# A change to a kernel

A Trainium2 kernel in raw Bass. Each change is traced through the code before it is run; then its result is given, and at the end why.

## The inputs

From the reference program:

~~~python
D_MODEL = 1024
BATCH = 1
SEQ = 512
DEPTH = 1
GM_WIDTH = D_MODEL // 2
GM_GROUPS = 8
GM_CHUNK = 128
DIL_PAIRS = ((128, 1), (512, 4), (2048, 16))
N_DIL = len(DIL_PAIRS)
HEADS_PER_GROUP = 8
HEAD_DIM = 64
ATT_WIDTH = HEADS_PER_GROUP * HEAD_DIM
N_ATT_HEADS = N_DIL * HEADS_PER_GROUP
ATT_BLOCK = 128
NEG_INF = -1e30
REL_BUCKETS = 32
REL_MAX_EXACT = 16
REL_MAX_DIST = 2048
N_EXPERTS = 32
TOP_K = 4
D_EXPERT = D_MODEL
SWIGLU_LIMIT = 7.0
SWIGLU_ALPHA = 1.702
MOE_BLOCK = 128
DN_ALPHA = (2 * DEPTH) ** 0.25
DN_BETA = (8 * DEPTH) ** -0.25
LN_EPS = 1e-5
UV_COLS = 2 * GM_WIDTH
QKV_COLS = N_DIL * 3 * ATT_WIDTH
GATE_COLS = 2 * D_MODEL
IN_COLS = UV_COLS + QKV_COLS + GATE_COLS
_first_inputs = first_inputs
_narrow_inputs = first_inputs
GRID_W = 64
CTX_LEN = 256
M_HEADS = 4
M_DH = 128
M_W = M_HEADS * M_DH
M_CHUNK = 128
CONV_W = 3
N_GATES = 4 * M_HEADS
A_HEADS = 8
A_KV = 2
A_REP = A_HEADS // A_KV
A_DH = 64
A_W = A_HEADS * A_DH
A_KVW = A_KV * A_DH
Q_BLOCK = 128
def setup_inputs(seed=0):
    out = dict(first_inputs(seed))
    for name, value in second_inputs(seed + 1).items():
        if name != "x":
            out[name + "_2"] = value
    return out
def setup_inputs(seed=0):
    import zlib
    import numpy as np
    out = dict(_drawn_inputs(seed))
    spreads = {}
    factors = {'conv_b_2': 64.0, 'mh_norm_w_2': 3.776}
    for name, (base, spread) in spreads.items():
        noise = np.random.default_rng([zlib.crc32(name.encode()), seed]).standard_normal(out[name].shape)
        drawn = base * np.exp(spread * noise) if base else spread * noise
        out[name] = __import__('jax').numpy.asarray(drawn.astype(out[name].dtype))
    for name, factor in factors.items():
        out[name] = (out[name] * factor).astype(out[name].dtype)
    return out
~~~

## The kernel

This version passes the check below. Parts that the changes do not touch are left out, as marked.

~~~python
from contextlib import ExitStack
import numpy as np
import concourse.bass as bass
from concourse import mybir
ALU = mybir.AluOpType
ACT = mybir.ActivationFunctionType
F32 = mybir.dt.float32
I32 = mybir.dt.int32
U32 = mybir.dt.uint32
AX_X = mybir.AxisListType.X
P = 128
T = 512
NT = T // P
D = 1024
KD = D // P
W = 512
HALVES = D // W
ALPHA = 2.0 ** 0.25
# ... lines 19 to 34 left out
MH, MD = 4, 128
PH, NK, PK = 8, 128, 16
PAIRS = PH * PK
NRING = 10
# ... lines 39 to 46 left out
def build(nc, A, K, out, dram):
    with ExitStack() as ctx:
# ... lines 49 to 52 left out
        mod = sb("mod", [P, 6 * D])
        x = sb("x", [P, NT, D])
        ps = ctx.enter_context(nc.psum_tensor("ps", [P, 8, W], F32))
# ... lines 56 to 58 left out
        with ExitStack() as early:
            wt = sb("wt", [P, NUNIT, 2, D], c=early)
            s_w = [nc.alloc_semaphore(f"e_w{u}") for u in range(NUNIT)]
# ... lines 62 to 68 left out
                hT = sb("hT", [P, KD, T], c=first)
# ... lines 70 to 76 left out
        mix = sb("mix", [P, NT, D])
        uv = sb("uv", [P, NRING, 2, D])
        with ExitStack() as second:
# ... lines 80 to 85 left out
            S = dict(ct=parts[0], va=parts[1].rearrange("p (t h c) -> p t h c", t=NA, h=MH), ko=parts[2],
# ... lines 87 to 96 left out
def first_mix(nc, A, K, dram, ident, tri, mod, x, ps, yT, hT, qkv, ring, mT, gB, s_wb):
# ... lines 98 to 117 left out
    with ExitStack() as ctx:
        def sb(name, shape, dt=F32):
            return ctx.enter_context(nc.sbuf_tensor(name, shape, dt))
        def sem(name):
            return take(nc, "f_" + name)
        with ExitStack() as ctx2:
# ... lines 124 to 170 left out
            s_part = sem("part")
# ... lines 172 to 187 left out
            s_hT = sem("hT")
# ... lines 189 to 199 left out
            s_sc = sem("sc")
# ... lines 201 to 234 left out
            with nc.Block() as block:
# ... lines 236 to 260 left out
                    def weights(n):
                        name = names[n]
                        if n >= NB:
                            sp.wait_ge(s_full, 4 * (n - NB + 1))
                        if name[:2] == "wa":
                            src = A["w_branch_a"].rearrange("(k p) n -> p k n", p=P)[:, :, int(name[2]) * W:(int(name[2]) + 1) * W]
                        else:
                            j = 11 + 2 * (name[1] == "b") + int(name[2]) if name[0] == "g" else n
                            src = A["w_in_units"][j].rearrange("p (k w) -> p k w", k=KD)
                        sp.dma_start(ring[:, n % NB, 0:src.shape[1]], src).then_inc(s_landed[n % NB], 16)
# ... lines 271 to 360 left out
                def _(pe):
# ... lines 362 to 393 left out
                    def project(m):
# ... lines 395 to 404 left out
                        for k in range(kt):
# ... lines 406 to 416 left out
                            else:
                                lhs, rhs = hT[:, k, j * P:(j + 1) * P], w
# ... lines 419 to 502 left out
                def _(act):
                    def root(n):
                        act.wait_ge(s_var, n)
                        act.activation(sd, sd, ACT.Sqrt).then_inc(s_sd, 1)
# ... lines 507 to 581 left out
                def _(dve):
                    count = [0]
                    def link(ins):
                        count[0] += 1
                        ins.then_inc(s_dve, 1)
                        dve.wait_ge(s_dve, count[0])
# ... lines 588 to 595 left out
                    def normalise(dst, src, t):
                        link(dve.tensor_scalar(dst, src, mv[:, t, 0:1], rstd[:, t:t + 1], ALU.subtract, ALU.mult))
# ... lines 598 to 748 left out
def first_merge(nc, A, K, dram, ident, tri, mod, x, ps, yT, hT, ring, mT, gB, blocks, pos, w4, wt, s_w, s_wb):
    PAD = 16
    with ExitStack() as ctx:
        def sb(name, shape, dt=F32):
            return ctx.enter_context(nc.sbuf_tensor("g_" + name, shape, dt))
        def sem(name):
            return take(nc, "g_" + name)
# ... lines 756 to 774 left out
        mv = small[:, 0:8].rearrange("p (t a) -> p t a", t=NT)
        st = small[:, 8:20].rearrange("p (a b) -> p a b", a=2)
        rstd = small[:, 20:24]
# ... lines 778 to 782 left out
        s_const, s_back, s_full, s_gate, s_branch, s_mix = (sem(n) for n in ("const", "back", "full", "gate", "branch", "mix"))
        s_dve, s_var, s_sd, s_h2, s_turn, s_h2T = (sem(n) for n in ("dve", "var", "sd", "h2", "turn", "h2T"))
        s_lg, s_ex, s_exp, s_mask, s_rank, s_pos, s_rows = (sem(n) for n in ("lg", "ex", "exp", "mask", "rank", "pos", "rows"))
        with nc.Block() as block:
# ... lines 787 to 867 left out
            def _(act):
                def root(n):
                    t = n // 2
                    act.wait_ge(s_var, n + 1)
                    act.activation(sd[:, t:t + 1], sd[:, t:t + 1], ACT.Sqrt).then_inc(s_sd, 1)
# ... lines 873 to 889 left out
            def _(dve):
                count = [0]
                def link(ins):
                    count[0] += 1
                    ins.then_inc(s_dve, 1)
                    dve.wait_ge(s_dve, count[0])
# ... lines 896 to 917 left out
                def choose(t):
                    dve.wait_ge(s_lg, t + 1)
                    link(dve.tensor_tensor(lg[:, t, :], ps[:, 2 * t, 0:NE], br[:, :], ALU.add))
                    link(dve.max(v8[:, t, :], lg[:, t, :]))
                    link(dve.max_index(i8[:, t, :], v8[:, t, :], lg[:, t, :]))
                    link(dve.tensor_copy(i8f[:, t, :], i8[:, t, :]))
                    link(dve.tensor_tensor(oh[:, t], iot[:, 0:NE].unsqueeze(1).broadcast_to([P, TOPK, NE]),
                                           i8f[:, t, 0:TOPK].unsqueeze(2).broadcast_to([P, TOPK, NE]), ALU.is_equal))
                    dve.tensor_reduce(mask[:, t, :], oh[:, t].rearrange("p k e -> p e k"), AX_X, ALU.add).then_inc(s_mask, 1)
# ... lines 927 to 972 left out
def experts(nc, A, K, dram, ident, ps, blocks, wt, s_w):
    with ExitStack() as ctx:
        def sb(name, shape, dt=F32):
            return ctx.enter_context(nc.sbuf_tensor("e_" + name, shape, dt))
        def sem(name):
            return take(nc, "e_" + name)
# ... lines 979 to 988 left out
        G, U, Y, XT, AT = range(5)
# ... lines 990 to 994 left out
        s_at, s_aT, s_y, s_out, s_dve, s_go = (sem(n) for n in ("at", "aTs", "y", "out", "dve", "go"))
# ... lines 996 to 998 left out
        with nc.Block() as block:
# ... lines 1000 to 1140 left out
            def _(dve):
                def body(i, first):
                    count = [0]
                    def link(ins):
                        count[0] += 1
                        ins.then_inc(s_dve, 1)
                        dve.wait_ge(s_dve, i * CHAIN + count[0])
# ... lines 1148 to 1173 left out
                def scaled(i):
                    dve.wait_ge(s_mm[11], i * 2 + 4)
                    dve.wait_ge(s_out, i * 32 + 32)
                    dve.tensor_tensor(yb[:, :], ps[:, Y, :], bias[:, 3, :], ALU.add).then_inc(s_y, 1)
# ... lines 1178 to 1187 left out
def second_project(nc, A, K, dram, ident, mod, x, ps, S, mix, pos, w4):
# ... lines 1189 to 1205 left out
    with ExitStack() as ctx:
        def sb(name, shape, dt=F32):
            return ctx.enter_context(nc.sbuf_tensor("p_" + name, shape, dt))
        def sem(name):
            return take(nc, "p_" + name)
        ring = sb("ring", [P, NSLOT, KD, W])
        hT = sb("hT", [P, KD, T])
# ... lines 1213 to 1223 left out
        mv = small[:, 0:8].rearrange("p (t a) -> p t a", t=NT)
        st = small[:, 8:20].rearrange("p (a b) -> p a b", a=2)
        rstd = small[:, 20:24]
# ... lines 1227 to 1231 left out
        s_h, s_ht, s_hT, s_full, s_free = sem("h"), sem("ht"), sem("hT"), sem("full"), sem("free")
        s_bg = sem("bg")
        s_dve, s_zp, s_conv, s_ct, s_kt, s_kc = sem("dve"), sem("zp"), sem("conv"), sem("ct"), sem("kt"), sem("kc")
        with nc.Block() as block:
            @block.sync
            def _(sp):
# ... lines 1238 to 1240 left out
                def weights(n):
                    (c0, width), slot = units[n]
                    sp.dma_start(ring[:, slot, :, 0:width], A["w_in_2"].rearrange("(k p) n -> p k n", p=P)[:, :, c0:c0 + width]
                                 ).then_inc(s_landed[slot], 16)
# ... lines 1245 to 1280 left out
            def _(pe):
# ... lines 1282 to 1291 left out
                def project(m):
                    n, kind, j, a = outputs[m]
                    (_, width), slot = units[n]
                    pe.wait_ge(s_landed[slot], 16 * seen[n])
                    if m >= NBANK:
                        pe.wait_ge(s_free, m - NBANK + 1)
                    for k in range(KD):
                        if kind == "z":
                            lhs = ring[:, slot, k, j * P:(j + 1) * P]
                            rhs = hTc[:, k, :] if a else hT[:, k, :]
                        else:
                            at = (hTc, j - NT) if j >= NT else (hT, j)
                            lhs, rhs = at[0][:, k, at[1] * P:(at[1] + 1) * P], ring[:, slot, k, 0:width]
                        last = nc.tensor.matmul(ps[:, m % NBANK, 0:rhs.shape[1]], lhs, rhs, start=(k == 0), stop=(k == KD - 1))
                    last.then_inc(s_full, 1)
# ... lines 1307 to 1334 left out
            def _(act):
                def scaled(t):
                    act.wait_ge(s_y[t], 16 * TOPK)
                    for k in range(TOPK):
                        last = act.activation(y[t % 2][:, k, :], y[t % 2][:, k, :], ACT.Copy, scale=w4[:, t, k:k + 1])
                    last.then_inc(s_sc, 1)
                def root(t):
                    act.wait_ge(s_var, t + 1)
                    act.activation(sd[:, t:t + 1], sd[:, t:t + 1], ACT.Sqrt).then_inc(s_sd, 1)
# ... lines 1344 to 1412 left out
            def _(dve):
                count = [0]
                def link(ins):
                    count[0] += 1
                    ins.then_inc(s_dve, 1)
                    dve.wait_ge(s_dve, count[0])
                def combined(t):
# ... lines 1420 to 1439 left out
                    dve.tensor_tensor(h[:, t % 2], h[:, t % 2], mod[:, 0:D], ALU.add).then_inc(s_h, 1)
                dve.wait_ge(s_modc, 16)
                dve.wait_ge(s_cx, 16)
                for i in range(NTC):
                    link(dve.tensor_tensor(h[:, i], h[:, i], modc[:, D:2 * D], ALU.mult))
                    dve.tensor_tensor(h[:, i], h[:, i], modc[:, 0:D], ALU.add).then_inc(s_h, 1)
# ... lines 1446 to 1460 left out
def second_heads(nc, A, K, dram, ident, tri, mod, ps, S, mix, s_wout):
    AHEADS, AKV, REP = 8, 2, 4
# ... lines 1463 to 1466 left out
    with ExitStack() as ctx:
        def sb(name, shape, dt=F32):
            return ctx.enter_context(nc.sbuf_tensor("h_" + name, shape, dt))
        def sem(name):
            return take(nc, "h_" + name)
        ct = S["ct"].rearrange("p (f t) -> p f t", f=8)
        zr, va, kt, om = S["zr"], S["va"], S["kt"], S["om"]
# ... lines 1474 to 1492 left out
        mh = sb("mh", [P, MH * MD])
        st = sb("st", [P, NT, MH, 6])
        mv = sb("mv", [P, NT * MH, 2])
        rs = sb("rs", [P, NT * MH])
        hm = mix[:, :, 0:MH * MD]
# ... lines 1498 to 1504 left out
        qT = sb("qT", [P, REP, T])
        kT = sb("kT", [P, TA])
        kw = qT[:, :, :].rearrange("p r t -> p (r t)").rearrange("p (b u s) -> p b u s", b=2, u=8)
# ... lines 1508 to 1515 left out
        s_cum, s_aa, s_ab, s_ar, s_ek, s_xk, s_eq, s_xq, s_wsc = (sem(n) for n in (
            "cum", "aa", "ab", "ar", "ek", "xk", "eq", "xq", "wsc"))
# ... lines 1518 to 1524 stand in the diff
        def logs(c):
# ... lines 1526 to 1529 left out
        def three(base, b):
            n = min(3, 8 - 3 * b)
            return slice(3 * b, 3 * b + n), ps[:, base + b, 0:n * (MD + 1)].rearrange("p (u c) -> p u c", u=n)
        def both(n):
# ... lines 1534 to 1536 left out
        with nc.Block() as block:
            @block.sync
            def _(sp):
                sp.dma_start(negm[:, :, :], K["negm"]).then_inc(s_load, 16)
                sp.dma_start(mh[:, :], A["mh_norm_w_2"].unsqueeze(0).broadcast_to([P, MH * MD])).then_inc(s_load, 16)
# ... lines 1542 to 1545 left out
                for u in range(2):
                    sp.dma_start(S["flat"][:, u * KD * W:(u + 1) * KD * W], A["w_out_2_units"][u]).then_inc(s_wout[u], 16)
            @block.gpsimd
            def _(pool):
                count = [0]
                def link(ins):
                    count[0] += 1
                    ins.then_inc(s_pool, 1)
                    pool.wait_ge(s_pool, count[0])
# ... lines 1555 to 1564 left out
                for t in range(NT):
                    for grp in range(3):
# ... lines 1567 to 1571 left out
                        for j, (z, w) in enumerate(((0, cos), (1, sin), (0, sin), (1, cos))):
                            last = pool.tensor_tensor(rt[:, j, 0:n], v[:, z], w, ALU.mult)
                        link(last)
# ... lines 1575 to 1580 stand in the diff
                    if i >= 2:
                        pe.wait_ge(s_ar, i - 1)
# ... lines 1583 to 1586 left out
                def products(i):
                    for d, hh in units():
                        t = steps[i][d]
                        last = nc.tensor.matmul(ps[:, d, hh * P:(hh + 1) * P], ct[:, hh, t * P:(t + 1) * P],
                                                ct[:, MH + hh, t * P:(t + 1) * P], start=True, stop=True)
# ... lines 1592 to 1636 left out
                pe.wait_ge(s_qk, 1)
# ... lines 1638 to 1642 left out
                last.then_inc(s_tq, 1)
                pe.wait_ge(s_qT, 1)
# ... lines 1645 to 1685 left out
            def _(act):
# ... lines 1687 to 1734 left out
                def exponentials(n):
                    act.wait_ge(s_am, n + 1)
                    if n >= 2:
                        act.wait_ge(s_at, n - 1)
                        act.wait_ge(s_rd, n - 1)
                    for g in range(AKV):
                        last = act.activation(pr[:, n % 2, g, :], both(n)[:, g * TA:(g + 1) * TA], ACT.Exp, scale=DH ** -0.5,
                                              bias=mxq[:, n % 2, g:g + 1], accum_out=dn[:, n % 2, g:g + 1])
                    last.then_inc(s_ae, 1)
# ... lines 1744 to 1756 left out
            def _(dve):
                count = [0]
                def link(ins):
                    count[0] += 1
                    ins.then_inc(s_dve, 1)
                    dve.wait_ge(s_dve, count[0])
# ... lines 1763 to 1840 left out
                dve.tensor_scalar(wsc[:, :, :], eq[:, 0], MD ** -0.5, None, ALU.mult).then_inc(s_wsc, 1)
                def decayed(c):
# ... lines 1843 to 1845 left out
                    dve.scalar_tensor_tensor(at, ps[:, 0:2, :], MD ** -0.5, at, ALU.mult, ALU.mult).then_inc(s_s, 1)
# ... lines 1847 to 1887 left out
                dve.tensor_scalar(rs[:, :], mv[:, :, 1], LN_EPS, None, ALU.add).then_inc(s_var, 1)
# ... lines 1889 to 1895 left out
                def denominators(n):
# ... lines 1897 to 1899 left out
                    dve.reciprocal(rd[:, n % 2, :], dn[:, n % 2, :]).then_inc(s_rd, 1)
                def outputs(t):
                    dve.wait_ge(s_ao, 2 * REP * (t + 1))
                    dve.tensor_copy(mix[:, t, MH * MD:], ps[:, 6 + t % 2, :]).then_inc(s_av, 1)
# ... lines 1904 to 1906 left out
                for n in range(PAIRS2):
# ... lines 1908 to 1910 left out
                    dve.tensor_copy(pT[:, n % 2].rearrange("p j q -> p (j q)"), both(n)).then_inc(s_aT, 1)
                    if n + 1 < PAIRS2:
                        denominators(n + 1)
                    if n + 2 < PAIRS2:
# ... lines 1915 to 1927 stand in the diff
NUNIT = 12
FIRST = NBLK + 1
ORDER = (0, 2, 1, 3)
def route_peer(nc, A, K, dram, ident, tri, mod, x, ps, mix, out, uv, s_wout):
    BATCH = PK
    NBATCH = NT * PH
    NR, ND, G = NRING, 8, 4
    TOTAL = NBATCH * BATCH
    HW = 2 * NK
    KEYS, WOUT = 5, 6
    SHIFT = NR - WOUT
    with ExitStack() as ctx:
        def sb(name, shape, dt=F32):
            return ctx.enter_context(nc.sbuf_tensor("q_" + name, shape, dt))
        def sem(name):
            return take(nc, "q_" + name)
        hT = sb("hT", [P, KD, T])
        wq = sb("wq", [P, 2, KD, HW])
        keysT = sb("keysT", [P, 2 * PH, NK])
        qT = sb("qT", [P, 2, T])
        sc = sb("sc", [P, 2, NT, 2, NK])
        ysum = sb("ysum", [P, 2, D])
# ... lines 1950 to 1969 left out
        wout = uv[:, 0:SHIFT].rearrange("p n a d -> p (n a d)").rearrange("p (u k w) -> p u k w", u=2, k=KD)
        ln1 = ysum
        tmp = mod[:, 0:D].rearrange("p (b c) -> p b c", b=2)
        junk = mod[:, 0:2 * D].rearrange("p (a d) -> p a d", a=2)
        fin = mod[:, 2 * D:3 * D]
# ... lines 1975 to 1977 left out
        mv = small[:, 0:8].rearrange("p (t a) -> p t a", t=NT)
        st = small[:, 8:20].rearrange("p (a b) -> p a b", a=2)
        rstd = small[:, 20:24]
        sd = small[:, 24:28]
        s_keys, s_ln1, s_ln2, s_tm, s_tT, s_kt, s_kT = (sem(n) for n in ("keys", "ln1", "ln2", "tm", "tT", "kt", "kT"))
        s_wq = [sem(f"wq{u}") for u in range(2)]
        s_full, s_mix, s_h, s_q, s_qe, s_sc, s_se = (sem(n) for n in ("full", "mix", "h", "q", "qe", "sc", "se"))
        s_u, s_v, s_ge, s_w, s_dg, s_f0, s_ev = (sem(n) for n in ("u", "v", "ge", "w", "dg", "f0", "ev"))
# ... lines 1986 to 1991 stand in the diff
            return (tri if n % ND < ND // 2 else spare)[:, n % (ND // 2), :]
        def tile_of(k):
            return ORDER[k % NT]
# ... lines 1995 to 2000 left out
        last_head = NT * (PH - 1)
        with nc.Block() as block:
            @block.sync
            def _(sp):
                sp.dma_start(keys, A["peer_keys_2"].rearrange("h a k d -> k (h a) d")).then_inc(s_keys, 16)
                for h in range(2):
                    sp.dma_start(wq[:, h].rearrange("p k w -> p (k w)"), A["peer_wq_2_units"][h]).then_inc(s_wq[h], 16)
                sp.dma_start(ln1[:, 0, :], A["ln1_g_2"].unsqueeze(0).broadcast_to([P, D])).then_inc(s_ln1, 16)
                sp.dma_start(ln1[:, 1, :], A["ln1_b_2"].unsqueeze(0).broadcast_to([P, D])).then_inc(s_ln1, 16)
                sp.dma_start(iot[:, :], K["iota"].unsqueeze(0)[:, 0:PK].broadcast_to([P, PK])).then_inc(s_iot, 16)
                for h in range(2, PH):
                    sp.wait_ge(s_q, NT if h == 2 else q_done(h - 2, 1))
                    sp.dma_start(wq[:, h % 2].rearrange("p k w -> p (k w)"), A["peer_wq_2_units"][h]).then_inc(s_wq[h % 2], 16)
                    if h == 2:
                        sp.wait_ge(s_h, NT)
                        sp.dma_start(ln2[:, 0, :], A["ln2_g_2"].unsqueeze(0).broadcast_to([P, D])).then_inc(s_ln2, 16)
                        sp.dma_start(ln2[:, 1, :], A["ln2_b_2"].unsqueeze(0).broadcast_to([P, D])).then_inc(s_ln2, 16)
                for i in range(NT):
                    sp.wait_ge(s_fin, i + 1)
                    sp.dma_start(out.rearrange("(t p) d -> t p d", p=P)[ORDER[i]], x[:, ORDER[i], :]).then_inc(s_out, 16)
# ... lines 2021 to 2033 stand in the diff
                                            in_=A["peer_uv"],
                                            in_offset=bass.IndirectOffsetOnAxis(ap=picks[:, n:n + 1], axis=0)
# ... lines 2036 to 2072 stand in the diff
                    pe.wait_ge(s_wq[h % 2], 16 * (h // 2 + 1))
                    pe.wait_ge(s_se, scores_done(h - 1))
                    for k in range(KD):
                        last = nc.tensor.matmul(ps[:, 6 + c, :], wq[:, h % 2, k, c * NK:(c + 1) * NK], hT[:, k, :],
                                                start=(k == 0), stop=(k == KD - 1))
                    last.then_inc(s_q, 1)
                def scores(h):
                    pe.wait_ge(s_qe, q_done(h, 1))
                    for i, t in enumerate(ORDER):
                        for c in range(2):
                            last = nc.tensor.matmul(ps[:, 6 + i // 2, (2 * (i % 2) + c) * NK:(2 * (i % 2) + c + 1) * NK],
                                                    qT[:, c, t * P:(t + 1) * P], keysT[:, 2 * h + c, :], start=True, stop=True)
                    last.then_inc(s_sc, 1)
                for i in range(NT):
                    for k in range(4):
# ... lines 2088 to 2108 stand in the diff
                    if j == 0 and t >= 2 and k >= 2:
                        pe.wait_ge(s_ev, k // 2)
                    fresh = j == 0 and (h == 0 or t >= 2)
                    closing = j == BATCH - 1 and (h == PH - 1 or t >= 2)
                    pe.wait_ge(s_uv[n % NR], 16 * (n // NR + 1))
                    pe.wait_ge(s_dg, n + 1)
                    for c in range(2):
# ... lines 2116 to 2126 stand in the diff
                def keep(m):
# ... lines 2128 to 2134 stand in the diff
                    act.wait_ge(s_var, i + 1)
                    act.activation(sd[:, t:t + 1], sd[:, t:t + 1], ACT.Sqrt).then_inc(s_sd, 1)
                def first_queries(i):
                    t = ORDER[i]
# ... lines 2139 to 2147 stand in the diff
                    act.copy(qT[:, c, :], ps[:, 6 + c, :]).then_inc(s_qe, 1)
                def scores(h):
# ... lines 2150 to 2152 left out
                    act.copy(sc[:, h % 2].rearrange("p (a i) c k -> p a (i c k)", a=2), ps[:, 6:8, :]).then_inc(s_se, 1)
                def exponentials(k):
                    act.wait_ge(s_g, k + 1)
                    act.activation(gt[:, k % 4, :], gt[:, k % 4, :], ACT.Exp, accum_out=gs[:, k % 4:k % 4 + 1]).then_inc(s_ex, 1)
                for m in range(NT):
                    keep(m)
                act.wait_ge(s_kt, 1)
# ... lines 2160 to 2192 stand in the diff
                    if k > last_head:
                        root(NT + k - 1 - last_head)
                root(2 * NT - 1)
            @block.vector
            def _(dve):
# ... lines 2198 to 2204 left out
                        dve.wait_ge(s_link, done[0])
                def link(ins):
# ... lines 2207 to 2217 stand in the diff
                    for a in range(2):
                        last = dve.bn_stats(st[:, a, :], x[:, t, a * W:(a + 1) * W])
# ... lines 2220 to 2234 stand in the diff
                    if part == 0:
                        dve.wait_ge(s_se, k + 1 if k < NT else scores_done(k // NT))
                        for c in range(2):
                            mark(dve.max(v16[:, c, 0:8], lists[c]))
                    elif part == 1:
                        for c in range(2):
                            mark(dve.max_index(i16[:, c, 0:8], v16[:, c, 0:8], lists[c]))
                    elif part == 2:
# ... lines 2243 to 2262 left out
                    elif part == 9:
                        mark(dve.max_index(p16[:, 8:16], t16[:, 8:16], cand2))
                        if k >= 4:
                            dve.wait_ge(s_w, (k - 3) * (BATCH // G))
                        dve.tensor_tensor(gt[:, k % 4, :], t16[:, :], t16[:, 0:1].broadcast_to([P, PK]), ALU.subtract).then_inc(s_g, 1)
# ... lines 2268 to 2278 left out
                    elif part == 14:
                        mark(dve.tensor_reduce(ijf[:, :, :], oneh[:, :, :, :], AX_X, ALU.add))
                    else:
                        mark(dve.scalar_tensor_tensor(ijf[:, 0, :], ijf[:, 0, :], float(NK), ijf[:, 1, :], ALU.mult, ALU.add))
                        settle()
                        dve.tensor_copy(picks[:, k * BATCH:(k + 1) * BATCH], ijf[:, 0, :]).then_inc(s_r, 1)
                        dve.wait_ge(s_r, k + 1)
                        dve.wait_ge(s_g, k + 1)
                def dot(n):
                    k, j = n // BATCH, n % BATCH
# ... lines 2289 to 2294 stand in the diff
                                             ALU.mult, ALU.mult, accum_out=ap[:, k % 2, j:j + 1]).then_inc(s_u, 1)
                def weights(k, g):
                    a = k % 2
                    if g == 0:
                        if k >= 2:
                            dve.wait_ge(s_dg, BATCH * (k - 1))
# ... lines 2301 to 2307 stand in the diff
                def gather_sum(k):
                    t = tile_of(k)
                    at = ysum[:, t - 2, :].rearrange("p (c d) -> p c d", c=2)
                    dve.wait_ge(s_v, BATCH * (k + 1))
                    if k < NT:
                        dve.tensor_copy(at, acc(t)).then_inc(s_ev, 1)
# ... lines 2314 to 2323 stand in the diff
                            gather_sum(k)
                            dve.wait_ge(s_ev, k // 2 + 1)
                            total = ysum[:, t - 2, :].rearrange("p (c d) -> p c d", c=2)
# ... lines 2327 to 2333 stand in the diff
                    elif step == 3:
                        link(dve.bn_aggr(mv[:, t, :], st.rearrange("p a b -> p (a b)")))
                    elif step == 4:
                        dve.tensor_scalar(sd[:, t:t + 1], mv[:, t, 1:2], LN_EPS, None, ALU.add).then_inc(s_var, 1)
                        if k == last_head:
                            dve.wait_ge(s_ln2, 32)
                        link(dve.scalar_tensor_tensor(x[:, t, :], x[:, t, :], mv[:, t, 0:1], ln2[:, 0, :], ALU.subtract, ALU.mult))
                    elif step == 5:
# ... lines 2342 to 2371 stand in the diff
def constants():
    i = np.arange(P)
    ident = np.eye(P, dtype=np.float32)
    before = (i[:, None] < i[None, :]).astype(np.float32)
# ... lines 2376 to 2379 left out
    for g, r in enumerate(DIL):
# ... lines 2381 to 2433 left out
~~~

## The check

Each version is built for the chip and then run in the instruction-level simulator with its race detector on. The run must end, and the outputs must be finite and agree with the reference within bounds. A version can fail by a data race, a semaphore race, a deadlock, NaN or inf, wrong values, a read of memory that it has not written, or a refusal by the build. The simulator fills memory that was never written with NaN and refuses most reads of bytes that still belong to an earlier tile. The race detector takes semaphore waits and drains, with what follows from them, as order. Queue order serves between TensorE's matmuls and transposes, except in the row-tile case below; on another engine it does not order a compute instruction's write after an earlier compute instruction's read, whatever the distance. It also counts as data races, when nothing orders them, two engines on one PSUM bank and 32-partition quadrant, reads included; two matmuls from different row tiles of one tiling mode into one bank and quadrant; and two Pool instructions in which different Q7 cores both read or both write the same 16 partitions, the cores being counted from each operand's start partition. A wait on an engine's compute instruction covers its earlier compute instructions. Most reads of SBUF or PSUM bytes last written under another tensor's name are refused, padding included.

## Change 1, to the kernel above

~~~diff
--- before.py
+++ after.py
@@ -1518,7 +1518,7 @@
         s_d, s_sc, s_s, s_st, s_sT, s_nm, s_ns, s_na, s_kw, s_kv, s_C, s_fin = (sem(n) for n in (
             "d", "sc", "s", "st", "sTs", "nm", "ns", "na", "kw", "kv", "C", "fin"))
         s_var, s_sd, s_sq, s_rq, s_rr, s_pool = (sem(n) for n in ("var", "sd", "sq", "rq", "rr", "pool"))
-        s_qk, s_tq, s_qT = sem("qk"), sem("tq"), sem("qTs")
+        s_qk, s_tq, s_qT, s_rs = sem("qk"), sem("tq"), sem("qTs"), sem("rs")
         s_as, s_am, s_ae, s_rd, s_ap, s_at, s_aT, s_ao, s_av = (sem(n) for n in ("as", "am", "ae", "rd", "ap", "at", "aTs", "ao", "av"))
         def units():
             return [(d, hh) for d in range(2) for hh in range(MH)]
@@ -1575,6 +1575,14 @@
                         pool.tensor_tensor(o[:, 0], rt[:, 0, 0:n], rt[:, 1, 0:n], ALU.subtract)
                         link(pool.tensor_tensor(o[:, 1], rt[:, 2, 0:n], rt[:, 3, 0:n], ALU.add))
                 pool.sem_inc(s_qk, 1)
+                pool.wait_ge(s_rs, 1)
+                for t in range(NT):
+                    at = hm[:, t, :].rearrange("p (h c) -> p h c", h=MH)
+                    four = slice(t * MH, (t + 1) * MH)
+                    link(pool.tensor_tensor(at, at, mv[:, four, 0:1].broadcast_to([P, MH, MD]), ALU.subtract))
+                    link(pool.tensor_tensor(at, at, rs[:, four].unsqueeze(2).broadcast_to([P, MH, MD]), ALU.mult))
+                    link(pool.tensor_tensor(hm[:, t, :], hm[:, t, :], mh[:, :], ALU.mult))
+                    link(pool.tensor_tensor(hm[:, t, :], hm[:, t, :], om[:, t, :], ALU.mult))
             @block.tensor
             def _(pe):
                 def spreads(i):
@@ -1915,13 +1923,7 @@
                         maximum(n + 2)
                     if n == 3:
                         dve.wait_ge(s_sd, 2)
-                        link(dve.reciprocal(rs[:, :], rs[:, :]))
-                    if 4 <= n < 12:
-                        for u in (2 * (n - 4), 2 * (n - 4) + 1):
-                            at = hm[:, u // MH, (u % MH) * MD:(u % MH + 1) * MD]
-                            link(dve.tensor_scalar(at, at, mv[:, u, 0:1], rs[:, u:u + 1], ALU.subtract, ALU.mult))
-                            link(dve.tensor_tensor(at, at, mh[:, (u % MH) * MD:(u % MH + 1) * MD], ALU.mult))
-                            link(dve.tensor_tensor(at, at, om[:, u // MH, (u % MH) * MD:(u % MH + 1) * MD], ALU.mult))
+                        dve.reciprocal(rs[:, :], rs[:, :]).then_inc(s_rs, 1)
                     if n % REP == 1 and n > REP:
                         outputs(n // REP - 1)
                 outputs(NT - 1)
@@ -1986,6 +1988,14 @@
         s_uv = [sem(f"uv{i}") for i in range(NR)]
         s_dve, s_var, s_sd, s_fin, s_out = (sem(n) for n in ("dve", "var", "sd", "fin", "out"))
         s_iot, s_link, s_g, s_ex, s_gr, s_r = (sem(n) for n in ("iota", "link", "g", "ex", "gr", "r"))
+        s_aff = sem("aff")
+        def bank(i):
+            return 6 if i == 0 else 2
+        FIRST_AFTER = {(0, 3): 1, (0, 11): 2, (1, 7): 3}
+        def groups(k):
+            if k < NBATCH - 1:
+                return [(G * g, G) for g in range(BATCH // G)]
+            return [(G * g, G) for g in range(BATCH // G - 1)] + [(BATCH - G + g, 1) for g in range(G)]
         def slot(n):
             return (n + SHIFT) % NR
         def dg(n):
@@ -2021,13 +2031,19 @@
                 sp.wait_ge(s_out, 16 * NT)
             @block.gpsimd
             def _(pool):
+                gain, shift, both = mod[:, 4 * D:5 * D], mod[:, 3 * D:4 * D], mod[:, D:2 * D]
+                pool.wait_ge(s_ln1, 32)
+                pool.tensor_tensor(both, ln1[:, 1, :], gain, ALU.mult).then_inc(s_aff, 1)
+                pool.wait_ge(s_aff, 1)
+                pool.tensor_tensor(gain, gain, ln1[:, 0, :], ALU.mult).then_inc(s_aff, 1)
+                pool.tensor_tensor(shift, shift, both, ALU.add).then_inc(s_aff, 1)
                 for n in range(TOTAL):
                     if n % BATCH == 0:
                         pool.wait_ge(s_r, n // BATCH + 1)
                     if n == KEYS:
                         pool.wait_ge(s_kt, 1)
-                    if n == WOUT:
-                        pool.wait_ge(s_full, 2 * NT)
+                    if n in (WOUT, WOUT + 2):
+                        pool.wait_ge(s_full, 2 * NT - 2 if n == WOUT else 2 * NT)
                     if n >= NR:
                         pool.wait_ge(s_v, n - NR + 1)
                     pool.indirect_dma_start(out=uv[:, slot(n), :, :].rearrange("p a d -> p (a d)"), out_offset=None,
@@ -2036,37 +2052,34 @@
                                             ).then_inc(s_uv[n % NR], 16)
             @block.tensor
             def _(pe):
-                def project(i):
+                def project(i, u):
                     t = ORDER[i]
-                    for u in range(2):
-                        pe.wait_ge(s_wout[u], 16)
-                        for k in range(KD):
-                            lhs = hT[:, k, t * P:(t + 1) * P] if k < 4 else mix[:, t, k * P:(k + 1) * P]
-                            last = nc.tensor.matmul(ps[:, 2 * i + u, :], lhs, wout[:, u, k, :], start=(k == 0), stop=(k == KD - 1))
-                        last.then_inc(s_full, 1)
+                    pe.wait_ge(s_wout[u], 16)
+                    for k in range(KD):
+                        lhs = hT[:, k, t * P:(t + 1) * P] if k < 4 else mix[:, t, k * P:(k + 1) * P]
+                        last = nc.tensor.matmul(ps[:, 2 * i + u, :], lhs, wout[:, u, k, :], start=(k == 0), stop=(k == KD - 1))
+                    last.then_inc(s_full, 1)
                 def first_queries(i):
                     t = ORDER[i]
                     pe.wait_ge(s_h, i + 1)
                     if i >= 1:
                         pe.wait_ge(s_se, i)
-                    if i == NT - 1:
-                        pe.wait_ge(s_mix, 2 * NT)
                     for b in range(2):
                         for k in range(4):
-                            last = nc.tensor.transpose(ps[:, 6 + b, k * P:(k + 1) * P],
+                            last = nc.tensor.transpose(ps[:, bank(i) + b, k * P:(k + 1) * P],
                                                        mix[:, t, (4 * b + k) * P:(4 * b + k + 1) * P], ident[:, :])
                         last.then_inc(s_tm, 1)
                     pe.wait_ge(s_tT, NT + 2 * i + 2)
                     pe.wait_ge(s_wq[0], 16)
                     for c in range(2):
                         for k in range(KD):
-                            last = nc.tensor.matmul(ps[:, 6, c * P:(c + 1) * P], wq[:, 0, k, c * NK:(c + 1) * NK],
+                            last = nc.tensor.matmul(ps[:, bank(i), c * P:(c + 1) * P], wq[:, 0, k, c * NK:(c + 1) * NK],
                                                     hT[:, k, t * P:(t + 1) * P], start=(k == 0), stop=(k == KD - 1))
                     last.then_inc(s_q, 1)
                     pe.wait_ge(s_qe, i + 1)
                     pe.wait_ge(s_kT, 1)
                     for c in range(2):
-                        last = nc.tensor.matmul(ps[:, 7, c * NK:(c + 1) * NK], qT[:, c, t * P:(t + 1) * P], keysT[:, c, :],
+                        last = nc.tensor.matmul(ps[:, bank(i) + 1, c * NK:(c + 1) * NK], qT[:, c, t * P:(t + 1) * P], keysT[:, c, :],
                                                 start=True, stop=True)
                     last.then_inc(s_sc, 1)
                 def queries(h, c):
@@ -2088,21 +2101,22 @@
                         last = nc.tensor.transpose(ps[:, i, k * P:(k + 1) * P], mix[:, ORDER[i], k * P:(k + 1) * P], ident[:, :])
                     last.then_inc(s_tm, 1)
                 pe.wait_ge(s_tT, 2)
-                project(0)
+                project(0, 0)
+                project(0, 1)
                 pe.wait_ge(s_keys, 16)
                 for c in range(2 * PH):
                     last = nc.tensor.transpose(ps[:, 4 + c // 4, (c % 4) * P:(c % 4 + 1) * P], keys[:, c, :], ident[:, :])
                 last.then_inc(s_kt, 1)
                 pe.wait_ge(s_tT, NT)
-                project(1)
+                project(1, 0)
                 pe.wait_ge(s_kT, 1)
                 first_queries(0)
-                project(2)
-                first_queries(1)
-                pe.wait_ge(s_se, 2)
-                project(3)
-                pe.wait_ge(s_mix, 2 * NT)
-                first_queries(2)
+                project(1, 1)
+                project(2, 0)
+                pe.wait_ge(s_se, 1)
+                project(3, 0)
+                project(2, 1)
+                project(3, 1)
                 for n in range(TOTAL):
                     k, j = n // BATCH, n % BATCH
                     h, t = k // NT, tile_of(k)
@@ -2116,11 +2130,14 @@
                         last = nc.tensor.matmul(acc(t)[:, c, :], dg(n), uv[:, slot(n), 1, c * W:(c + 1) * W],
                                                 start=fresh, stop=closing)
                     last.then_inc(s_v, 1)
-                    if k == 0 and j == 3:
-                        first_queries(3)
-                    if h + 1 < PH and k % NT == 0 and j in (7, 13):
-                        queries(h + 1, int(j == 13))
-                    if h + 1 < PH and k % NT == 1 and j == 5:
+                    if (k, j) in FIRST_AFTER:
+                        first_queries(FIRST_AFTER[k, j])
+                    if (k, j) == (1, BATCH - 1):
+                        pe.wait_ge(s_se, NT)
+                    for c in range(2):
+                        if h + 1 < PH and (k % NT, j) == (((1, 12), (2, 0)) if h == 0 else ((0, 7), (0, 13)))[c]:
+                            queries(h + 1, c)
+                    if h + 1 < PH and (k % NT, j) == ((2, 2) if h == 0 else (1, 5)):
                         scores(h + 1)
             @block.scalar
             def _(act):
@@ -2128,7 +2145,7 @@
                     i, b = (m, 0) if m < NT else ((m - NT) // 2, m % 2)
                     t = ORDER[i]
                     act.wait_ge(s_tm, m + 1)
-                    src = ps[:, m if m < NT else 6 + b, :]
+                    src = ps[:, m if m < NT else bank(i) + b, :]
                     act.copy(hT[:, 4 * b:4 * b + 4, t * P:(t + 1) * P], src.rearrange("p (k q) -> p k q", k=4)).then_inc(s_tT, 1)
                 def root(i):
                     t = ORDER[i % NT]
@@ -2139,9 +2156,9 @@
                     keep(NT + 2 * i)
                     keep(NT + 2 * i + 1)
                     act.wait_ge(s_q, i + 1)
-                    act.copy(qT[:, :, t * P:(t + 1) * P], ps[:, 6, 0:2 * P].rearrange("p (c q) -> p c q", c=2)).then_inc(s_qe, 1)
+                    act.copy(qT[:, :, t * P:(t + 1) * P], ps[:, bank(i), 0:2 * P].rearrange("p (c q) -> p c q", c=2)).then_inc(s_qe, 1)
                     act.wait_ge(s_sc, i + 1)
-                    act.copy(sc[:, 0, i].rearrange("p c k -> p (c k)"), ps[:, 7, 0:2 * NK]).then_inc(s_se, 1)
+                    act.copy(sc[:, 0, i].rearrange("p c k -> p (c k)"), ps[:, bank(i) + 1, 0:2 * NK]).then_inc(s_se, 1)
                 def queries(h, c):
                     act.wait_ge(s_q, q_done(h, c))
                     act.wait_ge(s_sc, scores_done(h - 1))
@@ -2160,33 +2177,37 @@
                 act.copy(keysT[:, :, :].rearrange("p (a b) k -> p a (b k)", a=4), ps[:, 4:8, :]).then_inc(s_kT, 1)
                 root(0)
                 first_queries(0)
+                exponentials(0)
                 root(1)
-                first_queries(1)
-                exponentials(0)
-                root(2)
-                root(3)
-                first_queries(2)
-                exponentials(1)
                 for k in range(NBATCH):
                     h = k // NT
-                    for g in range(BATCH // G):
-                        at = ap[:, k % 2, G * g:G * g + G]
-                        act.wait_ge(s_u, BATCH * k + G * (g + 1))
+                    if k == 1:
+                        root(3)
+                    for g, (j0, size) in enumerate(groups(k)):
+                        at = ap[:, k % 2, j0:j0 + size]
+                        act.wait_ge(s_u, BATCH * k + j0 + size)
                         act.activation(at, at, ACT.Gelu).then_inc(s_ge, 1)
                         act.wait_ge(s_w, k * (BATCH // G) + g + 1)
-                        for j in range(G * g, G * g + G):
+                        for j in range(j0, j0 + size):
                             n = k * BATCH + j
                             if n >= ND:
                                 act.wait_ge(s_v, n - ND + 1)
                             act.activation(dg(n), ident[:, :], ACT.Copy, scale=w[:, k % 2, j:j + 1]).then_inc(s_dg, 1)
-                        if k == 0 and g == 1:
+                        if (k, g) == (0, 0):
+                            root(2)
+                        if (k, g) == (0, 1):
+                            first_queries(1)
+                        if (k, g) == (0, 2):
+                            exponentials(1)
+                            first_queries(2)
+                        if (k, g) == (1, 1):
                             first_queries(3)
                         if h + 1 < PH:
-                            if k % NT == 0 and g == 3:
+                            if (k % NT, g) == ((1, 3) if h == 0 else (0, 3)):
                                 queries(h + 1, 0)
-                            if k % NT == 1 and g == 0:
+                            if (k % NT, g) == ((2, 0) if h == 0 else (1, 0)):
                                 queries(h + 1, 1)
-                            if k % NT == 1 and g == 2:
+                            if (k % NT, g) == ((2, 0) if h == 0 else (1, 2)):
                                 scores(h + 1)
                     if k + 2 < NBATCH:
                         exponentials(k + 2)
@@ -2207,11 +2228,13 @@
                     count[0] += 1
                     ins.then_inc(s_dve, 1)
                     dve.wait_ge(s_dve, count[0])
-                def normalise(i):
+                def residual(i, dots):
                     t = ORDER[i]
+                    if dots:
+                        dve.wait_ge(s_u, dots)
                     for hf in range(2):
                         at = x[:, t, hf * W:(hf + 1) * W]
-                        dve.wait_ge(s_full, 2 * i + hf + 1)
+                        dve.wait_ge(s_full, 2 * i + hf + 1 if i < 2 else 2 * hf + i + 3)
                         link(dve.tensor_tensor(tmp[:, hf], ps[:, 2 * i + hf, :], mod[:, 2 * D + hf * W:2 * D + (hf + 1) * W], ALU.mult))
                         dve.scalar_tensor_tensor(at, at, ALPHA, tmp[:, hf], ALU.mult, ALU.add).then_inc(s_mix, 1)
                     dve.wait_ge(s_mix, 2 * i + 2)
@@ -2220,15 +2243,20 @@
                     link(last)
                     link(dve.bn_aggr(mv[:, t, :], st.rearrange("p a b -> p (a b)")))
                     dve.tensor_scalar(sd[:, t:t + 1], mv[:, t, 1:2], LN_EPS, None, ALU.add).then_inc(s_var, 1)
+                def modulated(i):
+                    t = ORDER[i]
                     if i == 0:
-                        dve.wait_ge(s_ln1, 32)
+                        dve.wait_ge(s_aff, 3)
                         dve.wait_ge(s_tm, NT)
-                    link(dve.scalar_tensor_tensor(x[:, t, :], x[:, t, :], mv[:, t, 0:1], ln1[:, 0, :], ALU.subtract, ALU.mult))
+                    link(dve.scalar_tensor_tensor(mix[:, t, :], x[:, t, :], mv[:, t, 0:1], mod[:, 4 * D:5 * D], ALU.subtract, ALU.mult))
                     dve.wait_ge(s_sd, i + 1)
                     link(dve.reciprocal(rstd[:, t:t + 1], sd[:, t:t + 1]))
+                    dve.scalar_tensor_tensor(mix[:, t, :], mix[:, t, :], rstd[:, t:t + 1], mod[:, 3 * D:4 * D],
+                                             ALU.mult, ALU.add).then_inc(s_h, 1)
+                def scaled(i):
+                    t = ORDER[i]
+                    link(dve.scalar_tensor_tensor(x[:, t, :], x[:, t, :], mv[:, t, 0:1], ln1[:, 0, :], ALU.subtract, ALU.mult))
                     link(dve.scalar_tensor_tensor(x[:, t, :], x[:, t, :], rstd[:, t:t + 1], ln1[:, 1, :], ALU.mult, ALU.add))
-                    link(dve.tensor_tensor(mix[:, t, :], x[:, t, :], mod[:, 4 * D:5 * D], ALU.mult))
-                    dve.tensor_tensor(mix[:, t, :], mix[:, t, :], mod[:, 3 * D:4 * D], ALU.add).then_inc(s_h, 1)
                 def choose(k, part):
                     lists = [sc[:, (k // NT) % 2, k % NT, c, :] for c in range(2)]
                     settle()
@@ -2289,6 +2317,8 @@
                     dve.wait_ge(s_uv[n % NR], 16 * (n // NR + 1))
                     if n >= 2:
                         dve.wait_ge(s_u, n - 1)
+                    if j == 0 and k < NT:
+                        dve.wait_ge(s_h, k + 1)
                     if j == 0 and k >= 2:
                         dve.wait_ge(s_w, (k - 1) * (BATCH // G))
                     dve.scalar_tensor_tensor(junk[:, n % 2, :], uv[:, slot(n), 0, :], 1.0, mix[:, tile_of(k), :],
@@ -2301,7 +2331,8 @@
                         dve.wait_ge(s_ex, k + 1)
                         dve.reciprocal(gr[:, a:a + 1], gs[:, k % 4:k % 4 + 1]).then_inc(s_gr, 1)
                         dve.wait_ge(s_gr, k + 1)
-                    four = slice(G * g, G * g + G)
+                    j0, size = groups(k)[g]
+                    four = slice(j0, j0 + size)
                     dve.wait_ge(s_ge, k * (BATCH // G) + g + 1)
                     dve.scalar_tensor_tensor(w[:, a, four], ap[:, a, four], gr[:, a:a + 1], gt[:, k % 4, four],
                                              ALU.mult, ALU.mult).then_inc(s_w, 1)
@@ -2314,10 +2345,15 @@
                     else:
                         dve.wait_ge(s_ev, k // 2)
                         dve.tensor_tensor(at, acc(t), at, ALU.add).then_inc(s_ev, 1)
+                def earlier_heads():
+                    t = ORDER[-1]
+                    dve.wait_ge(s_ev, (NBATCH - 1) // 2)
+                    link(dve.tensor_tensor(fin, ysum[:, t - 2, :], mod[:, 5 * D:], ALU.mult))
+                    link(dve.scalar_tensor_tensor(x[:, t, :], x[:, t, :], ALPHA, fin, ALU.mult, ALU.add))
                 def finish(k, step):
                     t, i = tile_of(k), NT + k - last_head
                     if step == 0:
-                        if t < 2:
+                        if t < 2 or k == NBATCH - 1:
                             dve.wait_ge(s_v, BATCH * (k + 1))
                             total = acc(t)
                         else:
@@ -2327,7 +2363,7 @@
                         link(dve.tensor_tensor(fin.rearrange("p (c d) -> p c d", c=2), total,
                                                mod[:, 5 * D:].rearrange("p (c d) -> p c d", c=2), ALU.mult))
                     elif step == 1:
-                        link(dve.scalar_tensor_tensor(x[:, t, :], x[:, t, :], ALPHA, fin, ALU.mult, ALU.add))
+                        link(dve.scalar_tensor_tensor(x[:, t, :], x[:, t, :], ALPHA if k < NBATCH - 1 else 1.0, fin, ALU.mult, ALU.add))
                     elif step == 2:
                         for a in range(2):
                             link(dve.bn_stats(st[:, a, :], x[:, t, a * W:(a + 1) * W]))
@@ -2342,30 +2378,49 @@
                         dve.wait_ge(s_sd, i + 1)
                         link(dve.reciprocal(rstd[:, t:t + 1], sd[:, t:t + 1]))
                         dve.scalar_tensor_tensor(x[:, t, :], x[:, t, :], rstd[:, t:t + 1], ln2[:, 1, :], ALU.mult, ALU.add).then_inc(s_fin, 1)
-                normalise(0)
-                normalise(1)
+                RESIDUAL = ((), (), (0, 5), (1, 0))
+                MODULATED = ((), (), (0, 8), (1, 1))
+                SCALED = ((0, 0), (0, 2), (0, 9), (1, 10))
+                CHOICE = {1: {(0, 11): range(0, 6), (0, 12): range(6, 11), (0, 13): range(11, 16)},
+                          2: {(1, 2 + a): range(2 * a, 2 * a + 2) for a in range(8)},
+                          3: {**{(1, 11 + a): range(2 * a, 2 * a + 2) for a in range(5)}, **{(2, a): range(10 + a, 11 + a) for a in range(6)}},
+                          4: {(2, 6 + a): ((0, 1), (2,), (3, 4), (5,), (6, 7), (8,), (9, 10), (11, 12), (13, 14), (15,))[a] for a in range(10)}}
+                def opening(k, j):
+                    if k < 2:
+                        for i in range(NT):
+                            if (k, j) == RESIDUAL[i]:
+                                residual(i, BATCH * k + j + 1)
+                            if (k, j) == MODULATED[i]:
+                                modulated(i)
+                            if (k, j) == SCALED[i]:
+                                scaled(i)
+                    for c in range(1, NT + 1):
+                        for part in CHOICE[c].get((k, j), ()):
+                            choose(c, part)
+                residual(0, 0)
+                modulated(0)
                 dve.wait_ge(s_iot, 16)
                 for part in range(16):
                     choose(0, part)
-                normalise(2)
-                for part in range(16):
-                    choose(1, part)
-                normalise(3)
-                dve.wait_ge(s_mix, 2 * NT)
-                dve.wait_ge(s_h, NT)
+                residual(1, 0)
+                modulated(1)
                 for k in range(NBATCH):
                     for j in range(BATCH):
                         dot(k * BATCH + j)
-                        if k + 2 < NBATCH:
+                        if k > 2 and k + 2 < NBATCH:
                             choose(k + 2, j)
-                        if j % G == G - 1:
-                            weights(k, j // G)
+                        if (j + 1) in [j0 + size for j0, size in groups(k)]:
+                            weights(k, [j0 + size for j0, size in groups(k)].index(j + 1))
+                        if k <= 2:
+                            opening(k, j)
                         if j == 8 and 1 <= k <= last_head and tile_of(k - 1) >= 2:
                             gather_sum(k - 1)
                         if k > last_head and j in (6, 8, 10, 12, 14):
                             finish(k - 1, (j - 6) // 2)
                         if k > last_head + 1 and j == 4:
                             finish(k - 2, 5)
+                        if k == NBATCH - 1 and j == 2:
+                            earlier_heads()
                 finish(NBATCH - 2, 5)
                 for step in range(6):
                     finish(NBATCH - 1, step)
~~~

### Trace

1. The hunks in order.
- `second_heads`: new semaphore `s_rs`. Normalising `hm` (with `mv`, `rs`, `mh`, `om`) moves from Vector to Pool, after `s_rs`.
- `route_peer` helpers: `s_aff`, `bank(i)` (6, else 2), `FIRST_AFTER`, `groups(k)`.
- Pool: folds `ln1` into `mod[:, 4D:5D]` and `mod[:, 3D:4D]` through `mod[:, D:2D]`. The WOUT wait is split over n = 6 and n = 8.
- Tensor: `project(i, u)` is reordered; first queries 1 to 3 go into the batch loop on banks 2 and 3; query and score positions for head 1 move.
- Scalar: `root`, `first_queries` and `exponentials` are re-placed; group sizes change in the last batch.
- Vector: `normalise` becomes `residual`, `modulated` and `scaled`; choices 1 to 4 move into a table; `earlier_heads` is new; the last finish changes.

2. `second_heads`: is each operand ready for Pool? `pool.wait_ge(s_rs, 1)` follows the Vector reciprocal, so it covers the earlier Vector writes of `mv` and `rs`. All operands are SBUF tensors starting at partition 0, and each step goes through `link`, so successive steps on `hm` are ordered. Vector reaches n == 3 without needing this Pool block. The `s_load` waits behind `mh`, and the waits of the weight DMA into `S["flat"]`, are in omitted lines and are not judged.

3. Affine fold: `both` = beta·gain raises `s_aff` to 1. Pool waits for 1, then updates `gain` and `shift`. The new value (x−m)·(g·gain)·rstd + (b·gain + shift) equals the old formula. Vector waits for `s_aff` 3 before reading. `both` is also `junk[:, 1]`, but dots begin after `modulated(0)`, which holds that wait. `ln1` shares `ysum`, whose first later write is `gather_sum(1)` at k = 2, j = 8; the last `scaled`, at (1, 10), is linked before it. This closes.

4. `s_full` order: projections run (0,0), (0,1), (1,0), (1,1), (2,0), (3,0), (2,1), (3,1), giving counts 1 to 8. The Vector formula gives 1, 2, 3, 4, then 5 and 7 for i = 2, and 6 and 8 for i = 3. They agree. Gathers 6 and 7 land in slots 0 and 1, which hold unit 0 of `wout`; count 6 means that all four unit-0 projections are done. Gathers 8 and 9 take slots 2 and 3 after count 8.

5. PSUM before the loop: project(3,0) writes bank 6 after `s_se` 1, when the copies of first query 0 are complete. Queries 1 to 3 use banks 2 and 3. `residual(1)` has read those banks, since first query 1 waits for `s_h` 2. Tensor waits for `s_se` 4 after (1, 15). The definition of `acc` is omitted. No conflict appears in the printed lines.

6. `tmp` against `junk`: `residual(2)` at (0, 5) waits for `s_u` 6, so dots 0 to 5 are finished. It then waits for `s_mix` 6 before dot 6 can overwrite `tmp`. `residual(3)` at (1, 0) waits for `s_u` 17 likewise.

7. Progress through k = 0 on Scalar. Before the loop come `root(0)`, `first_queries(0)`, `exponentials(0)` and `root(1)`. Vector supplies `s_g` 1 from choice 0 and `s_var` 2 from `residual(1)`.
- Group 0: gelu after dot 3, four diagonals, then `root(2)` waits for `s_var` 3. Vector gives that at (0, 5), needing only `s_full` 7 and dots 4 and 5.
- Group 1: `first_queries(1)`. Tensor offers it after n = 3, with `s_h` 2 already reached.
- Group 2: `exponentials(1)` waits for `s_g` 2. `CHOICE[1]` places part 9 at (0, 12), which Vector reaches after `weights(0, 2)`; on Scalar that needs only work already issued. Then `first_queries(2)` needs `s_h` 3 from (0, 8).
- Group 3: gelu and diagonals 12 to 15. The batch's groups complete.

8. The end of that same trip is the unchanged pair `if k + 2 < NBATCH:` / `exponentials(k + 2)`. At k = 0 this is `exponentials(2)`, and its first line is `act.wait_ge(s_g, k + 1)`, here 3. When does Vector supply the third increment? The printed increment is in part 9 of `choose`, one per choice, matching that function's closing `dve.wait_ge(s_g, k + 1)`. Choices 0 and 1 give 2. Choice 2 gives the third.

9. Choice 2 formerly ran during k = 0 through `if k + 2 < NBATCH: choose(k + 2, j)`. The guard is now `k > 2 and k + 2 < NBATCH`, so the table rules: `CHOICE[2]` is `(1, 2 + a): range(2 * a, 2 * a + 2)`. Part 9 has a = 4, hence position (1, 6). Can Vector reach (1, 6) while Scalar stands at the end of k = 0?

10. At (1, 0) Vector runs dot 16 and `residual(3)`, whose waits are met; it raises `s_var` to 4. At (1, 1) it runs `modulated(3)`, which holds `dve.wait_ge(s_sd, 4)`. The fourth `s_sd` comes from `root(3)`, and Scalar issues that only under `if k == 1:`, at the top of the next trip, behind `exponentials(2)`. Scalar waits for Vector's (1, 6), and Vector at (1, 1) waits for Scalar's next trip. This is a cycle.

11. Is there another route to release it? Even past `modulated(3)`, `weights(1, 0)` at (1, 3) waits for `s_ge` 5, whose gelu is in Scalar's k = 1 trip, again behind `exponentials(2)`. So two separate waits lie ahead of (1, 6). No other engine has a printed increment of `s_sd`, `s_ge` or `s_g`. The architecture page of the Trainium skill says that each engine has its own instruction stream and program counter and synchronises through semaphores, so Scalar cannot step over its blocked wait.

12. Remaining places, briefly. `earlier_heads` folds in the `ysum` heads and then step 1 adds with factor 1.0, which matches the old sum. The last batch has seven groups, and `s_ge` and `s_w` count 4·31 + g + 1 on both engines. Neither is reached.

13. Ranking: the Scalar–Vector cycle across batches 0 and 1 depends on no schedule, since both sides are fixed program order. The omitted waits around the new Pool block remain only a possibility. The forecast is that the kernel stops with Scalar at `s_g` ≥ 3 and Vector at `s_sd` ≥ 4.

Verdict before the run: it deadlocks (chance of passing: 4 in 100).

### Result

The version deadlocked.

~~~text
DeadlockException: Deadlock detected!
simulate(): machine quiescent with 21 timeline(s) still parked — deadlock:
  core 0 I-11932: parked on SemWait { wait: SyncWait { sync_type: semaphore, id: 142, ant_name: Some("q_g"), wait_mode: sem_ge_imm, wait_value: Some(3), wait_reg: None }, receive_overhead_ns: 8 }
  core 0 I-13700: parked on SemWait { wait: SyncWait { sync_type: semaphore, id: 137, ant_name: Some("q_sd"), wait_mode: sem_ge_imm, wait_value: Some(4), wait_reg: None }, receive_overhead_ns: 7 }
  core 0 I-7241: parked on SemWait { wait: SyncWait { sync_type: semaphore, id: 114, ant_name: Some("q_q"), wait_mode: sem_ge_imm, wait_value: Some(4), wait_reg: None }, receive_overhead_ns: 0 }
  core 0 I-7372: parked on SemWait { wait: SyncWait { sync_type: semaphore, id: 119, ant_name: Some("q_v"), wait_mode: sem_ge_imm, wait_value: Some(17), wait_reg: None }, receive_overhead_ns: 8 }
[cut]
~~~

## Trying a fix

Steps 8 to 11 hold. In the cut message, `q_g` 3 is Scalar's `exponentials(2)` and `q_sd` 4 is Vector's `modulated(3)`. `q_q` 4 fits SP's `NT` wait and `q_v` 17 Pool's gather 26, both downstream. `exponentials(2)` has to follow choice 2's part 9 and precede batch 2.

~~~diff
--- before.py
+++ after.py
@@ -2202,4 +2202,5 @@
                             first_queries(2)
                         if (k, g) == (1, 1):
+                            exponentials(2)
                             first_queries(3)
                         if h + 1 < PH:
@@ -2210,5 +2211,5 @@
                             if (k % NT, g) == ((2, 0) if h == 0 else (1, 2)):
                                 scores(h + 1)
-                    if k + 2 < NBATCH:
+                    if 0 < k < NBATCH - 2:
                         exponentials(k + 2)
                     if k > last_head:
~~~

Scalar now reaches `root(3)` before needing `s_g` 3. Its gelu for group 1 of batch 1 already waits for dot (1, 7), which follows part 9 at (1, 6). `s_ex` keeps its order, and choices 3 and 4 raise `s_g` at (1, 15) and (2, 12), before the waits at the batch ends need more. The hidden risks are left-out overlays and banks (`acc`, `ln2`), and the new Pool block beside the weight load into `S["flat"]`. Chance of passing: 70 in 100.

The patched version passed the check.

The run confirms that the cycle is gone and that no second fault shows in the simulator; the patched version was not run on a chip. The patch cures the fault. Moving `exponentials(2)` into batch 1 adds no order beyond what is needed, since the group's gelu already waits for dot (1, 7), after part 9. It gives up no part of the change, and the printed code shows no other place to mend. The try's bound "precede batch 2" is needed: the call has to come before `exponentials(3)` at the end of batch 1, because `weights(2, 0)` waits for `s_ex` 3, a count that `exponentials(3)` would otherwise supply. It also has to come after `root(3)` and after the gelus of batch 1 that Vector needs on its way to part 9, so that Vector can reach that part.

## Why change 1 failed

The rule that decides is program order: an engine blocked on a semaphore cannot reach its later instructions, and the architecture page of the Trainium skill says that engines synchronise only through semaphores. A chip running the failing version would therefore hang too (not run).

In the passing kernel choice 2 ran inside batch 0 through `choose(k + 2, j)`, and `root(3)` came before the loop. The first placement protected the call at the end of batch 0. The second would not have been enough alone: with choice 2 in batch 1, the wait for `s_ge` 5 at (1, 3) would still lie ahead of part 9.

The trace in hindsight. No change to the forecast was called for. Steps 8 to 10 hold and decided the case. Step 11's second wait, `s_ge` 5, recounts as 4·1 + 0 + 1.

Steps 2 and 5 left doubts on omitted lines: the `s_load` and `S["flat"]` waits, and `acc`. The pass of the patched version, with those lines unchanged, settles them for the simulator only. The trace named no certain second fault.

To carry over. When work is moved later in one engine's loop, check every unmoved wait on its semaphore in the other engine's loop, and see whether the new position lies behind something that the waiting engine issues only afterwards.
